# A change to a kernel

A Trainium2 kernel in Tile. Each change is traced through the code before it is run; then its result is given, and at the end why.

## The inputs

From the reference program:

~~~python
D_MODEL = 1024
BATCH = 1
SEQ = 256
DEPTH = 4
N_MIXERS = 3
MEM_LEN = 256
EPS = 1e-6
DA_HEADS = 8
DA_QK_DIM = 64
DA_V_DIM = 2 * DA_QK_DIM
Q_BLOCK = 128
REL_BUCKETS = 32
REL_MAX_DIST = 128
HG_EXPAND = 128
HG_HEADS = D_MODEL // HG_EXPAND
HG_V_DIM = D_MODEL // HG_HEADS
HG_CHUNK = 64
SG_CHUNK = 128
SG_GROUPS = 8
SG_WIDTH = D_MODEL
SG_GROUP_DIM = SG_WIDTH // SG_GROUPS
CA_HEADS = 4
CA_HEAD_DIM = D_MODEL // CA_HEADS
D_FF = int(math.ceil(8 * D_MODEL / 3 / 256)) * 256
N_A = (DEPTH + 2) // 3
N_B = (DEPTH + 1) // 3
N_C = DEPTH // 3
kernel_name = "hybrid_diffattn_hgrn2_gmlp_trunk"
_drawn_inputs = setup_inputs
def setup_inputs(seed: int = 0) -> dict:
    key = jax.random.key(seed)
    k = jax.random.split(key, 32)
    f32 = jnp.float32
    def nrm(kk, shape, scale):
        return jax.random.normal(kk, shape, f32) * scale
    def gain(kk, shape):
        return 1.0 + nrm(kk, shape, 0.02)
    D = D_MODEL
    return {
        "x": nrm(k[0], (BATCH, SEQ, D), 1.0),
        "mem": nrm(k[1], (BATCH, MEM_LEN, D), 1.0),
        "rel_bias": nrm(k[2], (DA_HEADS, REL_BUCKETS), 0.5),
        "norm_mix": gain(k[3], (DEPTH, D)),
        "norm_cross": gain(k[4], (DEPTH, D)),
        "norm_ffn": gain(k[5], (DEPTH, D)),
        "norm_mem": gain(k[6], (D,)),
        "norm_final": gain(k[7], (D,)),
        "da_w_in": nrm(k[8], (N_A, D, 3 * D), D ** -0.5),
        "da_w_out": nrm(k[9], (N_A, D, D), D ** -0.5),
        "da_lq1": nrm(k[10], (N_A, DA_QK_DIM), 0.1),
        "da_lk1": nrm(k[11], (N_A, DA_QK_DIM), 0.1),
        "da_lq2": nrm(k[12], (N_A, DA_QK_DIM), 0.1),
        "da_lk2": nrm(k[13], (N_A, DA_QK_DIM), 0.1),
        "da_subln": gain(k[14], (N_A, DA_V_DIM)),
        "hg_w_in": nrm(k[15], (N_B, D, 4 * D), D ** -0.5),
        "hg_w_out": nrm(k[16], (N_B, D, D), D ** -0.5),
        "hg_lower_bounds": nrm(k[17], (DEPTH, HG_HEADS * HG_EXPAND), 0.5),
        "hg_onorm": gain(k[18], (N_B, HG_V_DIM)),
        "sg_w_in": nrm(k[19], (N_C, D, 2 * SG_WIDTH), D ** -0.5),
        "sg_w_out": nrm(k[20], (N_C, SG_WIDTH, D), SG_WIDTH ** -0.5),
        "sg_vnorm": gain(k[21], (N_C, SG_WIDTH)),
        "sg_w_s": nrm(k[22], (N_C, SG_GROUPS, SG_CHUNK, SG_CHUNK), SG_CHUNK ** -0.5),
        "sg_b_s": 1.0 + nrm(k[23], (N_C, SG_GROUPS, SG_CHUNK), 0.1),
        "ca_w_q": nrm(k[24], (DEPTH, D, D), D ** -0.5),
        "ca_w_kv": nrm(k[25], (DEPTH, D, 2 * D), D ** -0.5),
        "ca_w_o": nrm(k[26], (DEPTH, D, D), D ** -0.5),
        "ffn_w_gu": nrm(k[27], (DEPTH, D, 2 * D_FF), D ** -0.5),
        "ffn_w_down": nrm(k[28], (DEPTH, D_FF, D), D_FF ** -0.5),
    }
def setup_inputs(seed=0):
    import zlib
    import numpy as np
    out = dict(_drawn_inputs(seed))
    spreads = {}
    factors = {'norm_cross': 8.0,
     'norm_mem': 8.0,
     'norm_final': 2.861,
     'da_subln': 2.945,
     'hg_lower_bounds': 4.333,
     'hg_onorm': 6.032,
     'sg_vnorm': 8.0}
    for name, (base, spread) in spreads.items():
        noise = np.random.default_rng([zlib.crc32(name.encode()), seed]).standard_normal(out[name].shape)
        drawn = base * np.exp(spread * noise) if base else spread * noise
        out[name] = __import__('jax').numpy.asarray(drawn.astype(out[name].dtype))
    for name, factor in factors.items():
        out[name] = (out[name] * factor).astype(out[name].dtype)
    return out
~~~

## The kernel

This version passes the check below. Parts that the changes do not touch are left out, as marked.

~~~python
import math
from contextlib import ExitStack
import numpy as np
import concourse.bass as bass
import concourse.tile as tile
from concourse import mybir
from concourse._compat import with_exitstack
F32 = mybir.dt.float32
F32R = mybir.dt.float32r
U8 = mybir.dt.uint8
AF = mybir.ActivationFunctionType
ALU = mybir.AluOpType
AX = mybir.AxisListType
P = 128
D = 1024
S = 256
DEPTH = 4
# ... lines 18 to 21 left out
N_RAW, N_SPL = 3, 3
# ... lines 23 to 33 left out
    runs, lo = [], 0
# ... lines 35 to 39 left out
def level_masks():
# ... lines 41 to 43 left out
    for e in range(7):
        half = 1 << e
        out.append((s // (2 * half) == t // (2 * half)) & ((s // half) % 2 == 0) & ((t // half) % 2 == 1))
    return np.ascontiguousarray(np.stack(out, 1).astype(np.float32))
class Trunk:
    def __init__(self, ctx, tc, a, out):
        self.tc, self.nc, self.a, self.out = tc, tc.nc, a, out
        pool = lambda name, **kw: ctx.enter_context(tc.tile_pool(name=name, **kw))
        self.pc = pool("const", bufs=1)
# ... lines 53 to 60 stand in the diff
        self.plan = []
    def slab(self, i, shape, dt=F32, name=None):
        return self.pslab.tile(shape, dt, tag=f"S{i}", name=name)
    def small(self, shape, name, dt=F32, bufs=None):
        return self.psm.tile(shape, dt, name=name, tag=name, bufs=bufs)
    def ps(self, name="ps"):
        return self.pps.tile([P, 512], F32, tag="ps", name=name)
    def plan_block(self, w, cols, nk):
        self.plan.append(len(self.units))
        for u in range(nk // 2):
            self.units.append((w, cols, u))
    def load_to(self, n):
        nc = self.nc
        while self.n_load < min(n, len(self.units)):
            w, cols, u = self.units[self.n_load]
            width = sum(c for _, c in cols)
            r = self.pw.tile([P, 2, width], F32, tag="raw", bufs=N_RAW, name="wraw")
            o = 0
            for c0, cw in cols:
                nc.sync.dma_start(
                    out=r[:, :, o : o + cw],
                    in_=w[u * 256 : (u + 1) * 256, c0 : c0 + cw].rearrange("(k p) n -> p k n", p=P),
                )
                o += cw
            self.raw[self.n_load] = r
            self.n_load += 1
# ... lines 87 to 104 left out
    def block(self, xh, xl, nk, mode, done, width=1024):
# ... lines 106 to 113 left out
        acc = {}
        def mm(key, k, kk, wh, wl, parts):
            first, last = k == 0, k == nk - 1
            if key not in acc:
                acc[key] = self.pacc.tile([P, 512], F32, tag="acc", name="acc")
# ... lines 119 to 159 left out
    def act_split(self, hi, lo, src, g=None):
        nc = self.nc
        if g is None:
            nc.scalar.copy(hi, src)
            nc.vector.tensor_tensor(lo, src, hi.bitcast(F32), op=ALU.subtract)
        else:
            nc.scalar.activation(hi, src, AF.Copy, scale=g)
            nc.vector.scalar_tensor_tensor(lo, src, g, hi.bitcast(F32), op0=ALU.mult, op1=ALU.subtract)
    def transpose_split(self, src, hi, lo, chunks, gain):
        nc = self.nc
        for c in range(0, len(chunks), 2):
            ps = self.ps("pst")
            two = chunks[c : c + 2]
            for i, (cs, _) in enumerate(two):
                for t in range(2):
                    nc.tensor.transpose(
                        ps[:, i * 256 + t * P : i * 256 + (t + 1) * P], src[:, t, cs * P : (cs + 1) * P], self.ident
                    )
            if gain is None:
                c0 = two[0][1]
                n = len(two)
                self.act_split(
# ... lines 182 to 184 left out
            else:
                for i, (_, cd) in enumerate(two):
                    self.act_split(hi[:, cd, :], lo[:, cd, :], ps[:, i * 256 : (i + 1) * 256], gain(cd))
    def power(self, out, ss, n):
        nc = self.nc
        nc.vector.tensor_scalar(out, ss, 1.0 / n, EPS, op0=ALU.mult, op1=ALU.add)
        nc.gpsimd.tensor_tensor(out, out, self.mhalf[:, : out.shape[1]], op=ALU.pow)
    def sumsq(self, acc, src):
        junk = self.small([P, 512], "junk", bufs=1)
# ... lines 194 to 206 stand in the diff
        nc, a, tc = self.nc, self.a, self.tc
# ... lines 208 to 220 stand in the diff
        nc.scalar.dma_start(out=g2[16:18, :], in_=a["da_subln"])
        nc.scalar.dma_start(out=g2[18:19, :], in_=a["hg_onorm"])
        self.ones = self.pc.tile([P, P], F32, name="ones")
# ... lines 224 to 226 left out
        self.masks = self.pc.tile([P, 8, P], U8, name="masks")
        mf = self.slab(7, [P, 8, P], name="masksf")
        nc.scalar.dma_start(out=mf, in_=a["c_masks"])
        nc.gpsimd.tensor_copy(self.masks, mf)
        self.G = self.pc.tile([P, P + 19], F32, name="G")
        ps = self.ps("psg")
        nc.tensor.transpose(ps[:, :P], g1, self.ident)
        nc.tensor.transpose(ps[:, P : P + 19], g2, self.ident[:19, :19])
# ... lines 235 to 244 left out
        m = self.small([P, 8], "lbm", bufs=1)
        nc.vector.tensor_reduce(m, lbr.rearrange("p l c -> p c l"), axis=AX.X, op=ALU.max)
        e = self.small([P, 4, 8], "lbe", bufs=1)
        nc.vector.tensor_tensor(e, lbr, m.unsqueeze(1).to_broadcast([P, 4, 8]), op=ALU.subtract)
        nc.scalar.activation(e, e, AF.Exp)
        z = self.small([P, 8], "lbz", bufs=1)
        nc.vector.tensor_reduce(z, e.rearrange("p l c -> p c l"), axis=AX.X, op=ALU.add)
        nc.vector.reciprocal(z, z)
        sm = self.small([P, 2, 8], "lbs", bufs=1)
        nc.vector.tensor_tensor(sm, e[:, 0:2, :], z.unsqueeze(1).to_broadcast([P, 2, 8]), op=ALU.mult)
        self.lb = self.pc.tile([P, 2, 8], F32, name="lb")
# ... lines 256 to 265 stand in the diff
        nc.vector.tensor_reduce(ls, pr.rearrange("p a l d -> p (a l) d"), axis=AX.X, op=ALU.add)
        nc.scalar.activation(ls, ls, AF.Exp)
        self.lam = self.pc.tile([P, 2], F32, name="lam")
        self.gsub = self.pc.tile([P, 2], F32, name="gsub")
        nc.vector.tensor_tensor(self.lam, ls[:, 0:2], ls[:, 2:4], op=ALU.subtract)
        for j in range(2):
            li = 0.8 - 0.6 * math.exp(-0.3 * (3 * j))
            nc.vector.tensor_scalar_add(self.lam[:, j : j + 1], self.lam[:, j : j + 1], li)
# ... lines 274 to 280 stand in the diff
            nc.gpsimd.tensor_copy(tb[:, 255 - hi : 256 - lo], rel[:, b : b + 1].to_broadcast([8, n]))
        self.tbd = self.pd.tile([8, 384], F32, name="tbd")
# ... lines 283 to 288 stand in the diff
                self.sumsq(ss[:, t, n : n + 1], self.mem[:, t, n * 512 : (n + 1) * 512])
        st = self.small([P, 2], "sst", bufs=2)
        nc.vector.tensor_reduce(st, ss, axis=AX.X, op=ALU.add)
        r = self.small([P, 2], "rstd", bufs=2)
        self.power(r, st, D)
        for t in range(2):
            nc.vector.tensor_scalar_mul(self.mem[:, t], self.mem[:, t], r[:, t : t + 1])
        self.mh = self.slab(0, [P, 8, 256], F32R, name="mh")
        self.ml = self.slab(1, [P, 8, 256], F32R, name="ml")
        self.transpose_split(self.mem, self.mh, self.ml, [(c, c) for c in range(8)], self.g_mem)
    def begin_norm(self, pair, gain):
        self.xh = self.slab(pair, [P, 8, 256], F32R, name="xh")
        self.xl = self.slab(pair + 1, [P, 8, 256], F32R, name="xl")
        self.xss = self.small([P, 2, 2], "ss", bufs=2)
        self.xgain = gain
    def norm_half(self, n):
        for t in range(2):
            self.sumsq(self.xss[:, t, n : n + 1], self.x[:, t, n * 512 : (n + 1) * 512])
        self.transpose_split(self.x, self.xh, self.xl, [(c, c) for c in range(4 * n, 4 * n + 4)], self.xgain)
        if n == 1:
            st = self.small([P, 2], "sst", bufs=2)
            self.nc.vector.tensor_reduce(st, self.xss, axis=AX.X, op=ALU.add)
            self.rstd = self.small([P, 2], "rstd", bufs=2)
            self.power(self.rstd, st, D)
    def into_x(self, pair, gain):
# ... lines 314 to 316 left out
        def done(t, n, ps):
            xs = self.x[:, t, n * 512 : (n + 1) * 512]
            nc.vector.tensor_tensor(xs, ps, xs, op=ALU.add)
            if t == 1:
                if gain is not None:
# ... lines 322 to 325 left out
    def final_half(self, n):
        nc = self.nc
        if n == 0:
            self.xss = self.small([P, 2, 2], "ss", bufs=2)
        for t in range(2):
            self.sumsq(self.xss[:, t, n : n + 1], self.x[:, t, n * 512 : (n + 1) * 512])
        if n == 1:
            st = self.small([P, 2], "sst", bufs=2)
            nc.vector.tensor_reduce(st, self.xss, axis=AX.X, op=ALU.add)
            r = self.small([P, 2], "rstd", bufs=2)
            self.power(r, st, D)
            y = self.slab(9, [P, 2, D], name="y")
            for t in range(2):
                for n in range(2):
                    c = slice(n * 512, (n + 1) * 512)
                    nc.vector.scalar_tensor_tensor(
                        y[:, t, c], self.x[:, t, c], r[:, t : t + 1], self.gfin[:, c], op0=ALU.mult, op1=ALU.mult
                    )
                    nc.sync.dma_start(
                        out=self.out[0].rearrange("(t p) d -> p t d", p=P)[:, t, c], in_=y[:, t, c]
                    )
# ... lines 347 to 374 stand in the diff
        xh, xl = self.chunks(self.xh), self.chunks(self.xl)
        rstd = self.rstd
        def done_k(b, ps):
            nc.vector.tensor_tensor(
                kt[:, 2 * b : 2 * b + 2, :], ps.rearrange("p (c t) -> p c t", c=2),
                self.rb.unsqueeze(1).to_broadcast([P, 2, 256]), op=ALU.mult,
            )
        def done_q(b, ps):
# ... lines 383 to 443 stand in the diff
        nc = self.nc
# ... lines 445 to 451 stand in the diff
            nc.tensor.matmul(ps, lhsT=flip, rhs=rev[:, h : h + 2, :], start=True, stop=True)
# ... lines 453 to 470 stand in the diff
                    c = slice((hp * 2 + h) * P, (hp * 2 + h + 1) * P)
                    nc.vector.scalar_tensor_tensor(
                        ov[:, h, t, :], pv[:, h, t, :], r[:, i : i + 1], times[:, t, c], op0=ALU.mult, op1=ALU.mult
                    )
        self.transpose_split(o, oh, ol, [(2 * hp, 2 * hp), (2 * hp + 1, 2 * hp + 1)], lambda c: gain)
    def hgrn2(self, l, fill):
        nc = self.nc
        rstd = self.rstd
        xh, xl = self.chunks(self.xh), self.chunks(self.xl)
        q = self.slab(9, [P, 8, 256], name="hq")
        f = self.slab(10, [P, 8, 256], name="hf")
# ... lines 482 to 488 stand in the diff
        def done_g(t, n, ps):
            nc.scalar.activation(g[:, t, n * 512 : (n + 1) * 512], ps, AF.Silu, scale=rstd[:, t : t + 1])
        def done_f(b, ps):
            fs = f[:, 2 * b : 2 * b + 2, :]
            nc.vector.tensor_tensor(
                fs, ps.rearrange("p (c t) -> p c t", c=2), self.rb.unsqueeze(1).to_broadcast([P, 2, 256]), op=ALU.mult
            )
            nc.scalar.activation(fs, fs, AF.Sigmoid)
            for c in (2 * b, 2 * b + 1):
                nc.vector.tensor_scalar(
                    f[:, c, :], f[:, c, :], self.lb[:, 1, c : c + 1], self.lb[:, 0, c : c + 1], op0=ALU.mult, op1=ALU.add
                )
            nc.vector.tensor_scalar(kk[:, 2 * b : 2 * b + 2, :], fs, -1.0, 1.0, op0=ALU.mult, op1=ALU.add)
        def done_q(b, ps):
            qs = q[:, 2 * b : 2 * b + 2, :]
            nc.vector.tensor_tensor(
# ... lines 505 to 556 stand in the diff
            pso = self.ps("pso")
            for i in range(2):
                h = 2 * hp + i
                oo = i * 256
                hv = slice(h * P, (h + 1) * P)
                nc.tensor.matmul(pso[:, oo : oo + P], lhsT=A[:, 0, h, :], rhs=v[:, 0, hv], start=True, stop=True)
                nc.tensor.matmul(pso[:, oo + P : oo + 256], lhsT=A01[:, h, :], rhs=v[:, 0, hv], start=True, stop=False)
                nc.tensor.matmul(pso[:, oo + P : oo + 256], lhsT=A[:, 1, h, :], rhs=v[:, 1, hv], start=False, stop=True)
            if hp == 0:
                oh = self.slab(10, [P, 8, 256], F32R, name="oh")
                ol = self.slab(11, [P, 8, 256], F32R, name="ol")
            self.heads_out(o, pso, hp, oh, ol, self.g_on, g)
        fill()
        self.block(self.chunks(oh), self.chunks(ol), 8, "A", self.into_x(5, self.g_cross(l)))
    def sgu(self, l, fill):
        nc, a = self.nc, self.a
        rstd = self.rstd
        xh, xl = self.chunks(self.xh), self.chunks(self.xl)
        u = self.slab(9, [P, 8, 256], name="su")
        v = self.slab(10, [P, 2, D], name="sv")
# ... lines 577 to 582 left out
        nc.gpsimd.affine_select(
            out=w, in_=w, compare_op=ALU.is_ge, fill=0.0, base=0, pattern=[[0, 8], [-1, P]], channel_multiplier=1
        )
        for hq in range(2):
            ps = self.ps("psw")
            for i in range(4):
                nc.tensor.transpose(ps[:, i * P : (i + 1) * P], w[:, hq * 4 + i, :], self.ident)
            nc.scalar.copy(wT[:, hq * 4 : hq * 4 + 4, :], ps.rearrange("p (g t) -> p g t", g=4))
        ss = self.small([P, 2, 2], "vss", bufs=1)
        def done_v(t, n, ps):
            vs = v[:, t, n * 512 : (n + 1) * 512]
# ... lines 594 to 604 stand in the diff
        rv = self.small([P, 2], "vr", bufs=1)
        self.power(rv, st, D)
# ... lines 607 to 615 stand in the diff
                gi = 2 * gp + i
                for t in range(2):
# ... lines 618 to 621 left out
                nc.vector.scalar_tensor_tensor(
                    y[:, gi, :].rearrange("p (t s) -> p t s", t=2),
                    ps[:, i * 256 : (i + 1) * 256].rearrange("p (t s) -> p t s", t=2),
                    self.g_v(gi),
# ... lines 626 to 660 stand in the diff
            nc.vector.tensor_tensor(mx, mx, nsc, op=ALU.mult)
            for t in range(2):
                nc.scalar.activation(
                    e[:, t, :], ps[:, t * 256 : (t + 1) * 256], AF.Exp,
                    bias=mx[:, t : t + 1], scale=sc[:, t : t + 1], accum_out=sm[:, t : t + 1],
                )
            nc.vector.reciprocal(sm, sm)
            for t in range(2):
                nc.vector.tensor_scalar_mul(e[:, t, :], e[:, t, :], sm[:, t : t + 1])
            pst = self.ps("pse")
            for m in range(2):
                for t in range(2):
# ... lines 673 to 689 stand in the diff
        nc = self.nc
        rstd = self.rstd
# ... lines 692 to 694 left out
        xh, xl = self.chunks(self.xh), self.chunks(self.xl)
        c0 = 0
        for bi, w in enumerate(self.FFN_COLS):
            h = tmp[:, bi % 2]
            def done(t, n, ps):
                hs = h[:, t, :w]
                if n == 0:
                    nc.scalar.activation(hs, ps[:, :w], AF.Silu, scale=rstd[:, t : t + 1])
                else:
                    nc.vector.scalar_tensor_tensor(hs, ps[:, :w], rstd[:, t : t + 1], hs, op0=ALU.mult, op1=ALU.mult)
            self.block(xh, xl, 8, "A", done, width=2 * w)
# ... lines 706 to 712 left out
        last = l == DEPTH - 1
        if last:
            self.gfin = self.pslab.tile([P, D], F32, tag="S2", name="gfin")
            nc.scalar.dma_start(out=self.gfin, in_=self.a["norm_final"].partition_broadcast(P))
        self.block(
            lambda k: hh[k // 8][:, k % 8, :], lambda k: hl[k // 8][:, k % 8, :], DFF // P, "A",
            self.into_x(5, None if last else self.g_mix(l + 1)),
        )
    def make_plan(self):
        a = self.a
        full = [(0, 1024)]
# ... lines 724 to 746 stand in the diff
                self.plan_block(a["ffn_w_gu"][l], [(c0, w), (DFF + c0, w)], 8)
                c0 += w
# ... lines 749 to 765 stand in the diff
    ctx.enter_context(tc.nc.allow_non_contiguous_dma(reason="broadcast and transposed small loads"))
    Trunk(ctx, tc, args, out).run()
_INS = [
    "x", "mem", "rel_bias", "norm_mix", "norm_cross", "norm_ffn", "norm_mem", "norm_final",
    "da_w_in", "da_w_out", "da_lq1", "da_lk1", "da_lq2", "da_lk2", "da_subln",
    "hg_w_in", "hg_w_out", "hg_lower_bounds", "hg_onorm",
    "sg_w_in", "sg_w_out", "sg_vnorm", "sg_w_s", "sg_b_s",
    "ca_w_q", "ca_w_kv", "ca_w_o", "ffn_w_gu", "ffn_w_down",
]
def build(shapes):
# ... lines 776 to 780 left out
    out = nc.dram_tensor("out_0_dram", (1, S, D), F32, kind="ExternalOutput").ap()
# ... lines 782 to 784 left out
def constants():
    return {"c_ident": np.eye(P, dtype=np.float32), "c_flip": np.eye(P, dtype=np.float32)[::-1].copy(), "c_masks": level_masks()}
# ... lines 787 to 793 left out
~~~

## The check

Each version is built for the chip and then run in the instruction-level simulator with its race detector on. The run must end, and the outputs must be finite and agree with the reference within bounds. A version can fail by a data race, a semaphore race, a deadlock, NaN or inf, wrong values, a read of memory that it has not written, or a refusal by the build. The simulator fills memory that was never written with NaN and refuses most reads of bytes that still belong to an earlier tile. Tile gives a tile its slot at its first write; tiles of one tag take their slots in the order in which the code first writes them, while other ready work may be reordered; a deadlock over slots is found when the kernel is built.

## Change 1, to the kernel above

~~~diff
--- before.py
+++ after.py
@@ -53,8 +53,8 @@
         self.pslab = pool("slab", bufs=1)
         self.pw = pool("w", bufs=1)
         self.psm = pool("small", bufs=4)
-        self.pacc = pool("acc", bufs=5, space=bass.MemoryType.PSUM)
-        self.pps = pool("ps", bufs=3, space=bass.MemoryType.PSUM)
+        self.pacc = pool("acc", bufs=4, space=bass.MemoryType.PSUM)
+        self.pps = pool("ps", bufs=4, space=bass.MemoryType.PSUM)
         self.pd = pool("scratch", bufs=1, space=bass.MemoryType.DRAM)
         self.units, self.n_load, self.n_split, self.n_used = [], 0, 0, 0
         self.raw, self.spl = {}, {}
@@ -194,13 +194,13 @@
         self.nc.scalar.activation(junk[:, : src.shape[1]], src, AF.Square, accum_out=acc)
     def rows(self, rstd):
         nc = self.nc
-        dg = self.small([P, 2, P], "dg", bufs=1)
+        rb = self.small([P, 256], "rb", bufs=1)
+        dg = rb.rearrange("p (t d) -> p t d", t=2)
         ps = self.ps("psr")
         for t in range(2):
             nc.vector.tensor_scalar_mul(dg[:, t, :], self.ident, rstd[:, t : t + 1])
         for t in range(2):
             nc.tensor.matmul(ps[:, t * P : (t + 1) * P], lhsT=self.ones, rhs=dg[:, t, :], start=True, stop=True)
-        rb = self.small([P, 256], "rb", bufs=1)
         nc.vector.tensor_copy(rb, ps[:, :256])
         return rb
     def consts(self):
@@ -208,13 +208,15 @@
         self.ident = self.pc.tile([P, P], F32, name="ident")
         nc.sync.dma_start(out=self.ident, in_=a["c_ident"])
         self.x = self.pc.tile([P, 2, D], F32, name="x")
-        self.mem = self.slab(9, [P, 2, D], name="mem")
-        nc.sync.dma_start(out=self.x, in_=a["x"][0].rearrange("(t p) d -> p t d", p=P))
+        for n in range(2):
+            for t in range(2):
+                nc.sync.dma_start(
+                    out=self.x[:, t, n * 512 : (n + 1) * 512], in_=a["x"][0, t * P : (t + 1) * P, n * 512 : (n + 1) * 512]
+                )
         gx = [a["norm_mix"], a["norm_cross"], a["norm_ffn"], a["hg_lower_bounds"]]
         g1 = self.slab(10, [P, P], name="g1")
         for i, g in enumerate(gx):
             nc.scalar.dma_start(out=g1[i * 32 : (i + 1) * 32, :], in_=g.rearrange("l (c p) -> (l c) p", p=P))
-        nc.sync.dma_start(out=self.mem, in_=a["mem"][0].rearrange("(t p) d -> p t d", p=P))
         g2 = self.slab(11, [19, P], name="g2")
         nc.scalar.dma_start(out=g2[0:8, :], in_=a["norm_mem"].rearrange("(c p) -> c p", p=P))
         nc.scalar.dma_start(out=g2[8:16, :], in_=a["sg_vnorm"].rearrange("l (c p) -> (l c) p", p=P))
@@ -256,10 +258,12 @@
         nc.vector.tensor_tensor(self.lb[:, 0, :], sm[:, 0, :], sm[:, 1, :], op=ALU.add)
         nc.vector.tensor_tensor(self.lb[:, 0, :], self.lb[:, 0, :], sm[:, 0, :], op=ALU.subtract)
         nc.vector.tensor_scalar(self.lb[:, 1, :], self.lb[:, 0, :], -1.0, 1.0, op0=ALU.mult, op1=ALU.add)
-        lq = self.small([P, 4, 2, 64], "lq", bufs=1)
+        st = self.slab(8, [P, 1280], name="start")
+        self.flip = st[:, 1152:1280]
+        lq = st[:, 0:512].rearrange("p (a l d) -> p a l d", a=4, l=2)
         for i, n in enumerate(("da_lq1", "da_lk1", "da_lq2", "da_lk2")):
             nc.scalar.dma_start(out=lq[:, i], in_=a[n].partition_broadcast(P))
-        pr = self.small([P, 2, 2, 64], "lqp", bufs=1)
+        pr = st[:, 512:768].rearrange("p (a l d) -> p a l d", a=2, l=2)
         for i in range(2):
             nc.vector.tensor_tensor(pr[:, i], lq[:, 2 * i], lq[:, 2 * i + 1], op=ALU.mult)
         ls = self.small([P, 4], "lqs", bufs=1)
@@ -274,7 +278,7 @@
             nc.vector.tensor_scalar_mul(self.gsub[:, j : j + 1], self.g_sub[:, j : j + 1], 1.0 - li)
         rel = self.small([8, BUCKETS], "rel", bufs=1)
         nc.scalar.dma_start(out=rel, in_=a["rel_bias"])
-        tb = self.small([8, 384], "tb", bufs=1)
+        tb = st[:8, 768:1152]
         nc.gpsimd.memset(tb[:, 256:384], NEG)
         for b, lo, hi in bucket_runs():
             n = hi - lo + 1
@@ -283,6 +287,8 @@
         nc.scalar.dma_start(out=self.tbd, in_=tb)
     def memory(self):
         nc = self.nc
+        self.mem = self.slab(3, [P, 2, D], name="mem")
+        nc.scalar.dma_start(out=self.mem, in_=self.a["mem"][0].rearrange("(t p) d -> p t d", p=P))
         ss = self.small([P, 2, 2], "ss", bufs=2)
         for t in range(2):
             for n in range(2):
@@ -347,28 +353,25 @@
     def chunks(self, h):
         return lambda k: h[:, k, :]
     def mem_k(self, l):
-        nc = self.nc
-        self.kT = getattr(self, "kT", {})
-        kt = self.kT[l] = self.slab(2 + l % 2, [P, 8, 256], name=f"kT{l}")
+        kh = self.slab(2, [P, 8, 256], F32R, name=f"kh{l}")
+        kl = self.slab(4, [P, 8, 256], F32R, name=f"kl{l}")
+        self.kT = (kh, kl)
         def done(b, ps):
-            nc.scalar.copy(kt[:, 2 * b : 2 * b + 2, :], ps.rearrange("p (c t) -> p c t", c=2))
+            c = slice(2 * b, 2 * b + 2)
+            self.act_split(kh[:, c, :], kl[:, c, :], ps.rearrange("p (c t) -> p c t", c=2))
         self.block(self.chunks(self.mh), self.chunks(self.ml), 8, "B", done)
     def mem_v(self, l):
-        nc = self.nc
-        v = self.vm = self.slab(4, [P, 2, D], name=f"vm{l}")
+        vh = self.slab(3, [P, 2, D], F32R, name=f"vh{l}")
+        vl = self.slab(13, [P, 2, D], F32R, name=f"vl{l}")
+        self.vm = (vh, vl)
         def done(t, n, ps):
-            nc.scalar.copy(v[:, t, n * 512 : (n + 1) * 512], ps)
+            c = slice(n * 512, (n + 1) * 512)
+            self.act_split(vh[:, t, c], vl[:, t, c], ps)
         self.block(self.chunks(self.mh), self.chunks(self.ml), 8, "A", done)
-    def head_norm(self, o_ps, o, ss, hs, n_per):
-        pass
     def diff_attention(self, l, fill):
         nc, j = self.nc, l // 3
         rel = lambda c: self.rstd[:, c : c + 1]
         bias = self.slab(12, [P, NH, 256], name="bias")
-        if l == 0:
-            self.make_bias(bias)
-        else:
-            nc.scalar.dma_start(out=bias, in_=self.biasd)
         v = self.slab(11, [P, 2, D], name="dv")
         kt = self.slab(10, [P, 8, 256], name="dk")
         qt = self.slab(9, [P, 8, 256], name="dq")
@@ -383,61 +386,92 @@
             nc.scalar.copy(qt[:, 2 * b : 2 * b + 2, :], ps.rearrange("p (c t) -> p c t", c=2))
         def done_v(t, n, ps):
             nc.scalar.mul(v[:, t, n * 512 : (n + 1) * 512], ps, rstd[:, t : t + 1])
-        self.block(xh, xl, 8, "A", done_v)
         self.rb = self.rows(rstd)
         self.block(xh, xl, 8, "B", done_k)
         sc = self.small([P, 2], "dsc", bufs=1)
         nc.vector.tensor_scalar_mul(sc, rstd, 0.125)
         self.block(xh, xl, 8, "B", done_q)
-        e_all = self.slab(14, [P, 2, 2, 384], name="de")
-        at_all = self.slab(5, [P, 2, 2, 384], name="dat")
+        if l == 0:
+            self.make_bias(bias)
+        else:
+            nc.scalar.dma_start(out=bias, in_=self.biasd)
+        aT1 = self.slab(13, [P, 8, 256], name="daT1")
+        aT0 = self.slab(14, [P, 8, P], name="daT0")
+        s0 = self.small([P, 4, 2, 2], "ds0", bufs=1)
+        tiles = ((0, P), (1, 256))
+        for hp in range(4):
+            e_all = self.slab(7 + hp % 2, [P, 1536], name="de")
+            e = (
+                e_all[:, 0:512].rearrange("p (h c m) -> p h c m", h=2, c=2),
+                e_all[:, 512:1536].rearrange("p (h c m) -> p h c m", h=2, c=2),
+            )
+            lg0 = self.ps("pl0")
+            mx = self.small([P, 2, 4], "dmx", bufs=3)
+            sm = self.small([P, 2, 2, 2], "dsm", bufs=3)
+            for i in range(2):
+                h = 2 * hp + i
+                lg1 = self.ps("pl1")
+                for c in range(2):
+                    r = slice(c * 64, (c + 1) * 64)
+                    o0 = i * 256 + c * P
+                    nc.tensor.matmul(lg0[:, o0 : o0 + P], lhsT=qt[r, h, 0:P], rhs=kt[r, h, 0:P], start=True, stop=True)
+                    nc.tensor.matmul(
+                        lg1[:, c * 256 : (c + 1) * 256], lhsT=qt[r, h, P:256], rhs=kt[r, h, :], start=True, stop=True
+                    )
+                nc.vector.scalar_tensor_tensor(
+                    e[0][:, i], lg0[:, i * 256 : (i + 1) * 256].rearrange("p (c m) -> p c m", c=2), sc[:, 0:1],
+                    bias[:, h, P:256].unsqueeze(1).to_broadcast([P, 2, P]), op0=ALU.mult, op1=ALU.add,
+                )
+                nc.vector.scalar_tensor_tensor(
+                    e[1][:, i], lg1.rearrange("p (c m) -> p c m", c=2), sc[:, 1:2],
+                    bias[:, h, :].unsqueeze(1).to_broadcast([P, 2, 256]), op0=ALU.mult, op1=ALU.add,
+                )
+            for t, _ in tiles:
+                nc.vector.tensor_reduce(
+                    mx[:, t, :], e[t].rearrange("p h c m -> p (h c) m"), axis=AX.X, op=ALU.max, negate=True
+                )
+            for t, _ in tiles:
+                for i in range(2):
+                    for c in range(2):
+                        k = i * 2 + c
+                        nc.scalar.activation(
+                            e[t][:, i, c], e[t][:, i, c], AF.Exp, bias=mx[:, t, k : k + 1], accum_out=sm[:, t, i, c : c + 1]
+                        )
+            nc.vector.tensor_copy(s0[:, hp], sm[:, :, :, 0])
+            co = self.small([P, 2, 2], "dco", bufs=3)
+            nc.vector.reciprocal(co, sm[:, :, :, 1])
+            nc.vector.scalar_tensor_tensor(co, co, self.lam[:, j : j + 1], s0[:, hp], op0=ALU.mult, op1=ALU.mult)
+            for t, w in tiles:
+                for i in range(2):
+                    nc.vector.scalar_tensor_tensor(
+                        e[t][:, i, 0], e[t][:, i, 1], co[:, t, i : i + 1], e[t][:, i, 0], op0=ALU.mult, op1=ALU.subtract
+                    )
+            pt0, pt1 = self.ps("pat0"), self.ps("pat1")
+            for i in range(2):
+                nc.tensor.transpose(pt0[:, i * P : (i + 1) * P], e[0][:, i, 0], self.ident)
+                for b in range(2):
+                    o0 = i * 256 + b * P
+                    nc.tensor.transpose(pt1[:, o0 : o0 + P], e[1][:, i, 0, b * P : (b + 1) * P], self.ident)
+            c = slice(2 * hp, 2 * hp + 2)
+            nc.scalar.copy(aT0[:, c, :], pt0[:, :256].rearrange("p (h q) -> p h q", h=2))
+            nc.scalar.copy(aT1[:, c, :], pt1.rearrange("p (h q) -> p h q", h=2))
+        self.block(xh, xl, 8, "A", done_v)
+        if l == 0:
+            self.memory()
         o = self.slab(6, [P, 2, D], name="do")
-        oh = self.slab(7, [P, 8, 256], F32R, name="oh")
-        ol = self.slab(8, [P, 8, 256], F32R, name="ol")
         for hp in range(4):
             pso = self.ps("pso")
-            for h in (2 * hp, 2 * hp + 1):
-                e = e_all[:, h % 2]
-                lg = [self.ps("pl0"), self.ps("pl1")]
-                for c in range(2):
-                    r = slice(c * 64, (c + 1) * 64)
-                    nc.tensor.matmul(lg[c][:, 0:128], lhsT=qt[r, h, 0:128], rhs=kt[r, h, 0:128], start=True, stop=True)
-                    nc.tensor.matmul(lg[c][:, 128:384], lhsT=qt[r, h, 128:256], rhs=kt[r, h, :], start=True, stop=True)
-                mx = self.small([P, 2, 2], "dmx", bufs=3)
-                sm = self.small([P, 2, 2], "dsm", bufs=3)
-                for c in range(2):
-                    nc.vector.scalar_tensor_tensor(
-                        e[:, c, 0:128], lg[c][:, 0:128], sc[:, 0:1], bias[:, h, 128:256], op0=ALU.mult, op1=ALU.add
-                    )
-                    nc.vector.scalar_tensor_tensor(
-                        e[:, c, 128:384], lg[c][:, 128:384], sc[:, 1:2], bias[:, h, :], op0=ALU.mult, op1=ALU.add
-                    )
-                nc.vector.tensor_reduce(mx[:, :, 0], e[:, :, 0:128], axis=AX.X, op=ALU.max, negate=True)
-                nc.vector.tensor_reduce(mx[:, :, 1], e[:, :, 128:384], axis=AX.X, op=ALU.max, negate=True)
-                for c in range(2):
-                    for t, cs in ((0, slice(0, 128)), (1, slice(128, 384))):
-                        nc.scalar.activation(
-                            e[:, c, cs], e[:, c, cs], AF.Exp, bias=mx[:, c, t : t + 1], accum_out=sm[:, c, t : t + 1]
-                        )
-                nc.vector.reciprocal(sm, sm)
-                nc.vector.tensor_scalar_mul(sm[:, 1, :], sm[:, 1, :], self.lam[:, j : j + 1])
-                at = at_all[:, 0, h % 2]
-                atT = at_all[:, 1, h % 2]
-                for t, cs in ((0, slice(0, 128)), (1, slice(128, 384))):
-                    nc.vector.tensor_scalar_mul(e[:, 1, cs], e[:, 1, cs], sm[:, 1, t : t + 1])
-                    nc.vector.scalar_tensor_tensor(
-                        at[:, cs], e[:, 0, cs], sm[:, 0, t : t + 1], e[:, 1, cs], op0=ALU.mult, op1=ALU.subtract
-                    )
-                pst = self.ps("pat")
-                for b in range(3):
-                    nc.tensor.transpose(pst[:, b * P : (b + 1) * P], at[:, b * P : (b + 1) * P], self.ident)
-                nc.scalar.copy(atT, pst[:, :384])
-                oo = (h % 2) * 256
+            for i in range(2):
+                h = 2 * hp + i
+                oo = i * 256
                 hv = slice(h * P, (h + 1) * P)
-                nc.tensor.matmul(pso[:, oo : oo + P], lhsT=atT[:, 0:P], rhs=v[:, 0, hv], start=True, stop=True)
-                nc.tensor.matmul(pso[:, oo + P : oo + 256], lhsT=atT[:, P : 2 * P], rhs=v[:, 0, hv], start=True, stop=False)
-                nc.tensor.matmul(pso[:, oo + P : oo + 256], lhsT=atT[:, 2 * P :], rhs=v[:, 1, hv], start=False, stop=True)
-            self.heads_out(o, pso, hp, oh, ol, self.gsub[:, j : j + 1], None)
+                nc.tensor.matmul(pso[:, oo : oo + P], lhsT=aT0[:, h, :], rhs=v[:, 0, hv], start=True, stop=True)
+                nc.tensor.matmul(pso[:, oo + P : oo + 256], lhsT=aT1[:, h, 0:P], rhs=v[:, 0, hv], start=True, stop=False)
+                nc.tensor.matmul(pso[:, oo + P : oo + 256], lhsT=aT1[:, h, P:256], rhs=v[:, 1, hv], start=False, stop=True)
+            if hp == 0:
+                oh = self.slab(7, [P, 8, 256], F32R, name="oh")
+                ol = self.slab(8, [P, 8, 256], F32R, name="ol")
+            self.heads_out(o, pso, hp, oh, ol, self.gsub[:, j : j + 1], None, s0[:, hp])
         fill()
         self.block(self.chunks(oh), self.chunks(ol), 8, "A", self.into_x(5, self.g_cross(l)))
     def make_bias(self, bias):
@@ -445,7 +479,7 @@
         rev = self.slab(14, [P, NH, 256], name="biasrev")
         src = bass.AP(self.tbd.tensor, self.tbd.offset, [[1, P], [384, NH], [1, 256]])
         nc.scalar.dma_start(out=rev, in_=src)
-        flip = self.small([P, P], "flip", bufs=1)
+        flip = self.flip
         nc.scalar.dma_start(out=flip, in_=self.a["c_flip"])
         for h in range(0, NH, 2):
             ps = self.ps("psb")
@@ -453,18 +487,26 @@
             nc.scalar.copy(bias[:, h : h + 2, :], ps.rearrange("p (h m) -> p h m", h=2))
         self.biasd = self.pd.tile([P, NH, 256], F32, name="biasd")
         nc.scalar.dma_start(out=self.biasd, in_=bias)
-    def heads_out(self, o, pso, hp, oh, ol, gain, times):
+    def heads_out(self, o, pso, hp, oh, ol, gain, times, s0=None):
         nc = self.nc
         ov = o[:, :, hp * 256 : (hp + 1) * 256].rearrange("p t (h d) -> p h t d", h=2)
         pv = pso.rearrange("p (h t d) -> p h t d", h=2, t=2)
         ss = self.small([P, 4], "hss", bufs=2)
-        for i in range(4):
-            self.sumsq(ss[:, i : i + 1], pso[:, i * P : (i + 1) * P])
+        for h in range(2):
+            for t in range(2):
+                self.sumsq(ss[:, t * 2 + h : t * 2 + h + 1], pv[:, h, t, :])
+        if s0 is not None:
+            rs = self.small([P, 4], "hrs", bufs=2)
+            nc.vector.reciprocal(rs, s0.rearrange("p t h -> p (t h)"))
+            for _ in range(2):
+                nc.vector.tensor_tensor(ss, ss, rs, op=ALU.mult)
         r = self.small([P, 4], "hr", bufs=2)
         self.power(r, ss, P)
+        if s0 is not None:
+            nc.vector.scalar_tensor_tensor(r, r, -1.0, rs, op0=ALU.mult, op1=ALU.mult)
         for h in range(2):
             for t in range(2):
-                i = h * 2 + t
+                i = t * 2 + h
                 if times is None:
                     nc.vector.tensor_scalar_mul(ov[:, h, t, :], pv[:, h, t, :], r[:, i : i + 1])
                 else:
@@ -482,7 +524,7 @@
         kk = self.slab(11, [P, 8, 256], name="hk")
         sfx = self.slab(12, [P, 8, 256], name="hs")
         v = self.slab(14, [P, 2, D], name="hv")
-        g = self.slab(2, [P, 2, D], name="hg")
+        g = self.slab(3, [P, 2, D], name="hg")
         nc.gpsimd.memset(sfx, 1.0)
         def done_v(t, n, ps):
             nc.scalar.mul(v[:, t, n * 512 : (n + 1) * 512], ps, rstd[:, t : t + 1])
@@ -505,52 +547,54 @@
                 qs, ps.rearrange("p (c t) -> p c t", c=2), self.rb.unsqueeze(1).to_broadcast([P, 2, 256]), op=ALU.mult
             )
             nc.scalar.activation(qs, qs, AF.Silu)
-        self.block(xh, xl, 8, "A", done_v)
-        self.block(xh, xl, 8, "A", done_g)
         self.rb = self.rows(rstd)
         self.block(xh, xl, 8, "B", done_q)
         self.block(xh, xl, 8, "B", done_f)
-        qe = self.slab(5, [P, 8, 256], name="qe")
-        ke = self.slab(6, [P, 8, 256], name="ke")
+        qe = self.slab(4, [P, 8, 256], name="qe")
+        ke = self.slab(13, [P, 8, 256], name="ke")
         nc.gpsimd.memset(qe, 0.0)
         nc.gpsimd.memset(ke, 0.0)
         A = self.slab(7, [P, 2, 8, P], name="hA")
         A01 = self.slab(8, [P, 8, P], name="hA01")
         nc.gpsimd.memset(A, 0.0)
-        def scores(qs, ks, lev):
+        def scores(qs, ks, lev, hq):
             for t in range(2):
-                for hq in range(2):
+                ps = self.ps("psa")
+                for i in range(4):
+                    h = hq * 4 + i
+                    ts = slice(t * P, (t + 1) * P)
+                    nc.tensor.matmul(ps[:, i * P : (i + 1) * P], lhsT=ks[:, h, ts], rhs=qs[:, h, ts], start=True, stop=True)
+                nc.vector.copy_predicated(
+                    A[:, t, hq * 4 : hq * 4 + 4, :],
+                    self.masks[:, lev, :].unsqueeze(1).to_broadcast([P, 4, P]),
+                    ps.rearrange("p (h t) -> p h t", h=4),
+                )
+        for hq in range(2):
+            scores(q, kk, 0, hq)
+        for lev in range(8):
+            half = 1 << lev
+            nb = 256 // (2 * half)
+            for hq in range(2):
+                view = lambda x: x[:, hq * 4 : hq * 4 + 4].rearrange("p h (b s e) -> p (h b) s e", s=2, e=half)
+                fv, sv, qv, kv, qev, kev = (view(x) for x in (f, sfx, q, kk, qe, ke))
+                nc.vector.tensor_tensor(qev[:, :, 1, :], qv[:, :, 1, :], fv[:, :, 1, :], op=ALU.mult)
+                nc.gpsimd.tensor_tensor(kev[:, :, 0, :], kv[:, :, 0, :], sv[:, :, 0, :], op=ALU.mult)
+                if lev < 7:
+                    tot = fv[:, :, 1, half - 1 : half].to_broadcast([P, 4 * nb, half])
+                    nc.gpsimd.tensor_tensor(sv[:, :, 0, :], sv[:, :, 0, :], tot, op=ALU.mult)
+                    tot = fv[:, :, 0, half - 1 : half].to_broadcast([P, 4 * nb, half])
+                    nc.vector.tensor_tensor(fv[:, :, 1, :], fv[:, :, 1, :], tot, op=ALU.mult)
+                    scores(qe, ke, lev + 1, hq)
+                else:
                     ps = self.ps("psa")
                     for i in range(4):
                         h = hq * 4 + i
-                        ts = slice(t * P, (t + 1) * P)
-                        nc.tensor.matmul(ps[:, i * P : (i + 1) * P], lhsT=ks[:, h, ts], rhs=qs[:, h, ts], start=True, stop=True)
-                    nc.vector.copy_predicated(
-                        A[:, t, hq * 4 : hq * 4 + 4, :],
-                        self.masks[:, lev, :].unsqueeze(1).to_broadcast([P, 4, P]),
-                        ps.rearrange("p (h t) -> p h t", h=4),
-                    )
-        scores(q, kk, 0)
-        for lev in range(8):
-            half = 1 << lev
-            nb = 256 // (2 * half)
-            view = lambda x: x.rearrange("p h (b s e) -> p (h b) s e", s=2, e=half)
-            fv, sv, qv, kv, qev, kev = (view(x) for x in (f, sfx, q, kk, qe, ke))
-            nc.vector.tensor_tensor(qev[:, :, 1, :], qv[:, :, 1, :], fv[:, :, 1, :], op=ALU.mult)
-            nc.gpsimd.tensor_tensor(kev[:, :, 0, :], kv[:, :, 0, :], sv[:, :, 0, :], op=ALU.mult)
-            if lev < 7:
-                tot = fv[:, :, 1, half - 1 : half].to_broadcast([P, 8 * nb, half])
-                nc.gpsimd.tensor_tensor(sv[:, :, 0, :], sv[:, :, 0, :], tot, op=ALU.mult)
-                tot = fv[:, :, 0, half - 1 : half].to_broadcast([P, 8 * nb, half])
-                nc.vector.tensor_tensor(fv[:, :, 1, :], fv[:, :, 1, :], tot, op=ALU.mult)
-                scores(qe, ke, lev + 1)
-            else:
-                for hq in range(2):
-                    ps = self.ps("psa")
-                    for i in range(4):
-                        h = hq * 4 + i
-                        nc.tensor.matmul(ps[:, i * P : (i + 1) * P], lhsT=ke[:, h, 0:P], rhs=qe[:, h, P:256], start=True, stop=True)
+                        nc.tensor.matmul(
+                            ps[:, i * P : (i + 1) * P], lhsT=ke[:, h, 0:P], rhs=qe[:, h, P:256], start=True, stop=True
+                        )
                     nc.scalar.copy(A01[:, hq * 4 : hq * 4 + 4, :], ps.rearrange("p (h t) -> p h t", h=4))
+        self.block(xh, xl, 8, "A", done_v)
+        self.block(xh, xl, 8, "A", done_g)
         o = self.slab(9, [P, 2, D], name="ho")
         psos = []
         for hp in range(4):
@@ -594,11 +638,14 @@
             nc.scalar.activation(vs, ps, AF.Gelu, scale=rstd[:, t : t + 1])
             self.sumsq(ss[:, t, n : n + 1], vs)
         def done_u(b, ps):
-            us = u[:, 2 * b : 2 * b + 2, :]
+            c = slice(2 * b, 2 * b + 2)
+            us = u[:, c, :]
             nc.vector.tensor_tensor(
                 us, ps.rearrange("p (c t) -> p c t", c=2), self.rb.unsqueeze(1).to_broadcast([P, 2, 256]), op=ALU.mult
             )
             nc.scalar.activation(us, us, AF.Gelu)
+            nc.vector.tensor_tensor(y[:, c, :], y[:, c, :], us, op=ALU.mult)
+            self.act_split(oh[:, c, :], ol[:, c, :], y[:, c, :])
         self.block(xh, xl, 8, "A", done_v)
         st = self.small([P, 2], "vst", bufs=1)
         nc.vector.tensor_reduce(st, ss, axis=AX.X, op=ALU.add)
@@ -607,9 +654,6 @@
         for t in range(2):
             nc.vector.tensor_scalar_mul(v[:, t], v[:, t], rv[:, t : t + 1])
         self.rb = self.rows(rstd)
-        self.block(xh, xl, 8, "B", done_u)
-        oh = self.slab(7, [P, 8, 256], F32R, name="oh")
-        ol = self.slab(8, [P, 8, 256], F32R, name="ol")
         for gp in range(4):
             ps = self.ps("psm")
             for i in range(2):
@@ -626,35 +670,40 @@
                     bb[:, gi, :].unsqueeze(1).to_broadcast([P, 2, P]),
                     op0=ALU.mult, op1=ALU.add,
                 )
-            c = slice(2 * gp, 2 * gp + 2)
-            nc.vector.tensor_tensor(y[:, c, :], y[:, c, :], u[:, c, :], op=ALU.mult)
-            self.act_split(oh[:, c, :], ol[:, c, :], y[:, c, :])
+        oh = self.slab(7, [P, 8, 256], F32R, name="oh")
+        ol = self.slab(8, [P, 8, 256], F32R, name="ol")
+        self.block(xh, xl, 8, "B", done_u)
         fill()
         self.block(self.chunks(oh), self.chunks(ol), 8, "A", self.into_x(5, self.g_cross(l)))
-    def cross(self, l, fill):
-        nc = self.nc
-        rstd, kt, vm = self.rstd, self.kT[l], self.vm
-        qt = self.slab(9, [P, 8, 256], name="cq")
+    def cross(self, l):
+        nc = self.nc
+        rstd = self.rstd
+        kh, kl = self.kT
+        qh = self.slab(9, [P, 8, 256], F32R, name="cqh")
+        ql = self.slab(12, [P, 8, 256], F32R, name="cql")
         e_all = self.slab(10, [P, 4, 2, 256], name="ce")
-        eT_all = self.slab(11, [P, 4, 2, 256], name="ceT")
+        eh = self.slab(11, [P, 4, 2, 256], F32R, name="ceh")
+        el = self.slab(14, [P, 4, 2, 256], F32R, name="cel")
         sc = self.small([P, 2], "csc", bufs=1)
         nsc = self.small([P, 2], "cns", bufs=1)
         nc.vector.tensor_scalar_mul(sc, rstd, 0.0625)
         nc.vector.tensor_scalar_mul(nsc, rstd, -0.0625)
         def done_q(b, ps):
-            nc.scalar.copy(qt[:, 2 * b : 2 * b + 2, :], ps.rearrange("p (c t) -> p c t", c=2))
+            c = slice(2 * b, 2 * b + 2)
+            self.act_split(qh[:, c, :], ql[:, c, :], ps.rearrange("p (c t) -> p c t", c=2))
         self.block(self.chunks(self.xh), self.chunks(self.xl), 8, "B", done_q)
-        oh = self.slab(7, [P, 8, 256], F32R, name="oh")
-        ol = self.slab(8, [P, 8, 256], F32R, name="ol")
         for h in range(4):
-            e, eT = e_all[:, h], eT_all[:, h]
+            e = e_all[:, h]
             ps = self.ps("psl")
             for t in range(2):
+                n = 0
                 for d in range(2):
-                    nc.tensor.matmul(
-                        ps[:, t * 256 : (t + 1) * 256], lhsT=qt[:, 2 * h + d, t * P : (t + 1) * P], rhs=kt[:, 2 * h + d, :],
-                        start=d == 0, stop=d == 1,
-                    )
+                    for q_, k_ in ((qh, kh), (qh, kl), (ql, kh)):
+                        nc.tensor.matmul(
+                            ps[:, t * 256 : (t + 1) * 256], lhsT=q_[:, 2 * h + d, t * P : (t + 1) * P],
+                            rhs=k_[:, 2 * h + d, :], start=n == 0, stop=n == 5,
+                        )
+                        n += 1
             mx = self.small([P, 2], "cmx", bufs=3)
             sm = self.small([P, 2], "csm", bufs=3)
             nc.vector.tensor_reduce(mx, ps.rearrange("p (t m) -> p t m", t=2), axis=AX.X, op=ALU.max)
@@ -673,17 +722,24 @@
                     nc.tensor.transpose(
                         pst[:, m * 256 + t * P : m * 256 + (t + 1) * P], e[:, t, m * P : (m + 1) * P], self.ident
                     )
-            nc.scalar.copy(eT, pst.rearrange("p (m t) -> p m t", m=2))
+            self.act_split(eh[:, h], el[:, h], pst.rearrange("p (m t) -> p m t", m=2))
+        self.mem_v(l)
+        vh, vl = self.vm
+        oh = self.slab(7, [P, 8, 256], F32R, name="oh")
+        ol = self.slab(8, [P, 8, 256], F32R, name="ol")
+        for h in range(4):
             pso = self.ps("pso")
             for d in range(2):
+                c = slice((2 * h + d) * P, (2 * h + d + 1) * P)
+                n = 0
                 for m in range(2):
-                    c = slice((2 * h + d) * P, (2 * h + d + 1) * P)
-                    nc.tensor.matmul(
-                        pso[:, d * 256 : (d + 1) * 256], lhsT=vm[:, m, c], rhs=eT[:, m, :], start=m == 0, stop=m == 1
-                    )
+                    for v_, e_ in ((vh, eh), (vh, el), (vl, eh)):
+                        nc.tensor.matmul(
+                            pso[:, d * 256 : (d + 1) * 256], lhsT=v_[:, m, c], rhs=e_[:, h, m, :], start=n == 0, stop=n == 5
+                        )
+                        n += 1
             c = slice(2 * h, 2 * h + 2)
             self.act_split(oh[:, c, :], ol[:, c, :], pso.rearrange("p (c t) -> p c t", c=2))
-        fill()
         self.block(self.chunks(oh), self.chunks(ol), 8, "A", self.into_x(5, self.g_ffn(l)))
     FFN_COLS = [512] * 5 + [256]
     def ffn(self, l):
@@ -724,23 +780,17 @@
         def cols(w, *idx):
             for i in idx:
                 self.plan_block(w, [(i * 1024, 1024)], 8)
-        cols(a["ca_w_kv"][0], 0)
         for l in range(DEPTH):
             if l % 3 == 0:
-                cols(a["da_w_in"][l // 3], 2, 1, 0)
-                cols(a["ca_w_kv"][l], 1)
-                cols(a["da_w_out"][l // 3], 0)
+                cols(a["da_w_in"][l // 3], 1, 0, 2)
             elif l % 3 == 1:
-                cols(a["hg_w_in"][0], 2, 3, 0, 1)
-                cols(a["ca_w_kv"][l], 1)
-                cols(a["hg_w_out"][0], 0)
+                cols(a["hg_w_in"][0], 0, 1, 2, 3)
             else:
                 cols(a["sg_w_in"][0], 1, 0)
-                cols(a["ca_w_kv"][l], 1)
-                cols(a["sg_w_out"][0], 0)
+            cols(a["ca_w_kv"][l], 0)
+            cols((a["da_w_out"], a["hg_w_out"], a["sg_w_out"])[l % 3][l // 3], 0)
             cols(a["ca_w_q"][l], 0)
-            if l + 1 < DEPTH:
-                cols(a["ca_w_kv"][l + 1], 0)
+            cols(a["ca_w_kv"][l], 1)
             cols(a["ca_w_o"][l], 0)
             c0 = 0
             for w in self.FFN_COLS:
@@ -749,17 +799,15 @@
             self.plan_block(a["ffn_w_down"][l], full, DFF // P)
     def run(self):
         self.make_plan()
-        self.load_to(1)
         self.consts()
-        self.memory()
+        self.load_to(N_RAW)
         self.begin_norm(5, self.g_mix(0))
         self.norm_half(0)
         self.norm_half(1)
-        self.mem_k(0)
         for l in range(DEPTH):
             mixer = (self.diff_attention, self.hgrn2, self.sgu)[l % 3]
-            mixer(l, lambda: self.mem_v(l))
-            self.cross(l, (lambda: self.mem_k(l + 1)) if l + 1 < DEPTH else (lambda: None))
+            mixer(l, lambda: self.mem_k(l))
+            self.cross(l)
             self.ffn(l)
 @with_exitstack
 def trunk_kernel(ctx: ExitStack, tc: tile.TileContext, args, out):
~~~

### Trace

1. Inventory, in diff order.
 - Pools: `acc` goes from 5 to 4 and `ps` from 3 to 4, 8 banks in both versions.
 - `rows`: `dg` becomes a view of `rb`.
 - `consts`: x is loaded in four DMAs. `lq`, `pr`, `tb` and `flip` move into a slab S8 tile `start`.
 - `memory`: `mem` moves to S3.
 - `mem_k`, `mem_v`: split F32R pairs in S2/S4 and S3/S13.
 - `diff_attention`: logits are packed into `lg0`/`lg1`; attention is stored transposed in S13/S14; the V product follows later with `s0`.
 - `heads_out`: index `t * 2 + h`, plus an optional rescale.
 - `hgrn2`: g in S3, qe in S4, ke in S13, levels split by `hq`.
 - `sgu`: `done_u` runs last.
 - `cross`: three-term split products, with `mem_v` inside.
 - `make_plan` and `run`: reordered.

2. Does `acc` with 4 slots hold one block? `done(t, n, ps)` has 2×2 keys and `done(b, ps)` has b = 0..3, since `2 * b : 2 * b + 2` covers 8 chunks. Four tiles are open at once. The next block's first accumulator waits for a `done` of the block before it, and the printed `done` bodies need no later accumulator. The body of `block` is left out.

3. `rows`: dg[:, 0] is rb[:, 0:128] and dg[:, 1] is rb[:, 128:256]. Both are multiplied in, both matmuls read them, then `tensor_copy(rb, ps[:, :256])` overwrites. The copy reads the matmuls' output, so it cannot precede their reads. Closed.

4. The `start` tile: 0:512 is 4·2·64, 512:768 is 2·2·64, 768:1152 is the table and 1152:1280 is flip, all disjoint. `self.flip` is written by `nc.scalar.dma_start(out=flip, ...)` in `make_bias` before the matmul reads it. S8 is next taken by `e_all` at hp = 1, after `make_bias`. S7 held `masksf`, read only in `consts`. There is no cycle over these slots.

5. x arrives in quarters (t, n) in {0,1}², covering all 2×1024 columns. `mem` is written by DMA in `memory` before `sumsq`. `memory()` runs in layer 0 after the `done_v` block, before `fill()` calls `mem_k(0)`, which reads mh and ml. Closed.

6. Plan against use. Layer 0: w_in 1, 0, 2 meets done_k, done_q, done_v; then kv 0 in `fill`, w_out, w_q, kv 1 in `mem_v`, w_o. hgrn2: 0, 1, 2, 3 meets q, f, v, g. sgu: 1, 0 meets v, u. The orders agree.

7. Logits of the diff attention, hp = 0, i = 0. For c = 0, r = 0:64; for c = 1, r = 64:128. The writes are `lg0[:, o0 : o0 + P]` with o0 = 0, then 128, and `lg1[:, c * 256 : (c + 1) * 256]` at columns 0 and 256. i = 1 writes lg0 at 256 and 384. At hp = 3 the columns are the same. Columns are disjoint and every group is closed by start and stop, so the has_written bits do no harm.

8. Are two TensorE writes in one bank ordered here? The operands `qt[r, h, 0:P]` and `kt[r, h, 0:P]` have K = 64 and start at partition 0 for c = 0 and at 64 for c = 1. By the Trainium skill's page on TensorE, the row tile follows from the operands' start partition, and matmuls in distinct row groups run concurrently, starting about 4 ns apart. So c = 0 and c = 1 are different row tiles.

9. Which bank does each write? The removed lines had `lg = [self.ps("pl0"), self.ps("pl1")]` and wrote `lg[c]`: one bank per row tile. The new lg0 is one [P, 512] F32 tile, exactly one 2 KiB bank, and c = 0 and c = 1 both write it over all 128 output partitions. lg1 is shared the same way, 256 columns each.

10. Does anything separate them? The Trainium skill's PSUM page says different row tiles cannot access the same bank at once, that software must synchronise them, and that such a pair raises the collision error at 4 or more columns. Between two TensorE instructions Tile gives queue order only, which is not enough across row tiles. Issue order is lg0/c0, lg1/c0, lg0/c1, lg1/c1: the two lg1 writes have only a 128-column matmul of row group 64 between them, and no semaphore. lg1/c0 (row group 0) can still be streaming 256 columns when lg0/c1 and lg1/c1 (row group 64) start. The conflict stands, in layer 0's first hp and again in layer 3.

11. The arithmetic nearby. co = λ·s0/s1, then e0 ← e1·co − e0 = −s0·a. `heads_out` multiplies ss by 1/s0 twice and r by −1/s0, restoring sign and scale. `s0[:, hp]` is (t, h) and ss uses t·2+h. `k = i * 2 + c` matches "(h c)". Values agree.

12. The `ps` ring at hp = 0: lg0, lg1, lg1, pt0, then pt1 in lg0's slot, whose readers are earlier. No deadlock.

13. Slabs elsewhere. `do` in S6 is first written after `done_v` has read xl. hgrn2's qe (S4) and ke (S13) no longer displace xh and xl, which done_v and done_g read later. `mem_k(1)` takes S2 and S4 after qe's last matmul. cross takes S9–S12 and S14 after the mixer's last reads, and `vl` takes S13 after ke. `gfin` in S2 follows kh's last read.

14. sgu: y must be live while xh and xl are read. y's slab is in left-out lines, so it is not judged. The products in `cross` run n = 0..5 with start and stop right, K = 128 throughout, so one row group.

15. Space: slab 13 may be a new 8 KiB tag, while dg, lq, lqp, tb and flip free about 6 KiB. Left-out lines hold the rest, so no total can be formed.

16. Weighing: the one fault that follows from printed lines is the shared bank of lg0 and lg1 between row tiles 0 and 64, met in layer 0 before any output. Space and sgu's y stay unseen and weigh less. The forecast is a PSUM bank conflict reported as a race; a pass would need the checker to treat queue order as enough.

Verdict before the run: it fails with a data race (chance of passing: 32 in 100).

### Result

The version failed with a data race.

~~~text
PsumBankConflict: PSUM bank conflict (core 0): PE WRITE(pl0_725) and the earlier PE WRITE(pl0_725) both use PSUM bank 6, partitions 0-31, and nothing orders them: the earlier instruction is PE instruction #409 and engine PE is only synchronized with PE instructions through #406. PSUM collision: two Tensor Engine matmuls from different row tiles (stationary operands at SBUF partitions 0 and 64, tiling mode 64x128) write the same PSUM bank quadrant (partitions 0-127 and 0-127) without ordering. The PE array runs different row tiles of one tiling mode concurrently; on trn2 this is NRT error 1004 (PSUM_COLLISION) at 4 or more fp32 columns per matmul and silently wrong sums at 1-2 columns.
Prior Instruction I-729 :  PE Matmult wait:S[Activation_49]>=34 out=[dt.float32@pl0_725_set:[[512, 128], [1, 128]]] in=[dt.float32@dk_233_set:[[2048, 64], [1, 128]], dt.float32@dq_234_set:[[2048, 64], [1, 128]]] start_tensor_calc=True stop_tensor_calc=True tile_size=(64, 128) tile_position=(0, 0) 
Current Instruction I-731 :  PE Matmult out=[dt.float32@pl0_725_set+128:[[512, 128], [1, 128]]] in=[dt.float32@dk_233_set+131072:[[2048, 64], [1, 128]], dt.float32@dq_234_set+131072:[[2048, 64], [1, 128]]] start_tensor_calc=True stop_tensor_calc=True tile_size=(64, 128) tile_position=(64, 0)  update:S[PE_49]+=3
~~~

## Trying a fix

Steps 8 to 10 found this fault. I-729 and I-731 are the first head's c = 0 and c = 1 writes to lg0, pl0_725 in bank 6, from stationary partitions 0 and 64. lg1 repeats the slip. Each c needs its own bank, as the removed lines gave it.

~~~diff
--- before.py
+++ after.py
@@ -406,25 +406,20 @@
                 e_all[:, 512:1536].rearrange("p (h c m) -> p h c m", h=2, c=2),
             )
-            lg0 = self.ps("pl0")
             mx = self.small([P, 2, 4], "dmx", bufs=3)
             sm = self.small([P, 2, 2, 2], "dsm", bufs=3)
             for i in range(2):
                 h = 2 * hp + i
-                lg1 = self.ps("pl1")
+                lg = [self.ps("pl0"), self.ps("pl1")]
                 for c in range(2):
                     r = slice(c * 64, (c + 1) * 64)
-                    o0 = i * 256 + c * P
-                    nc.tensor.matmul(lg0[:, o0 : o0 + P], lhsT=qt[r, h, 0:P], rhs=kt[r, h, 0:P], start=True, stop=True)
-                    nc.tensor.matmul(
-                        lg1[:, c * 256 : (c + 1) * 256], lhsT=qt[r, h, P:256], rhs=kt[r, h, :], start=True, stop=True
-                    )
-                nc.vector.scalar_tensor_tensor(
-                    e[0][:, i], lg0[:, i * 256 : (i + 1) * 256].rearrange("p (c m) -> p c m", c=2), sc[:, 0:1],
-                    bias[:, h, P:256].unsqueeze(1).to_broadcast([P, 2, P]), op0=ALU.mult, op1=ALU.add,
-                )
-                nc.vector.scalar_tensor_tensor(
-                    e[1][:, i], lg1.rearrange("p (c m) -> p c m", c=2), sc[:, 1:2],
-                    bias[:, h, :].unsqueeze(1).to_broadcast([P, 2, 256]), op0=ALU.mult, op1=ALU.add,
-                )
+                    nc.tensor.matmul(lg[c][:, 0:P], lhsT=qt[r, h, 0:P], rhs=kt[r, h, 0:P], start=True, stop=True)
+                    nc.tensor.matmul(lg[c][:, P:384], lhsT=qt[r, h, P:256], rhs=kt[r, h, :], start=True, stop=True)
+                for c in range(2):
+                    nc.vector.scalar_tensor_tensor(
+                        e[0][:, i, c], lg[c][:, 0:P], sc[:, 0:1], bias[:, h, P:256], op0=ALU.mult, op1=ALU.add
+                    )
+                    nc.vector.scalar_tensor_tensor(
+                        e[1][:, i, c], lg[c][:, P:384], sc[:, 1:2], bias[:, h, :], op0=ALU.mult, op1=ALU.add
+                    )
             for t, _ in tiles:
                 nc.vector.tensor_reduce(
~~~

Each logit bank is now written by one row tile, 128 plus 256 columns out of 512. A slot passes to another row tile only after the Vector reads of its earlier tile, so an ordering exists. Two heads open four tiles in turn, each freed by its own reads, so the four-slot ring should not deadlock. The layout of e is unchanged. The risk left is a second fault in the later mixers or the bounds, which the first failure hid; it weighs moderately. Chance of passing: 85 in 100.

The patched version passed the check.

The run confirms the cure in the simulator; the patched version was not run on a chip. `lg[c]` gives each row tile its own bank. Six `ps` tiles per `hp` now share the four slots in place of five, so waits for a free slot may be added. It gives up packing two heads' first-half logits in `lg0`: four logit tiles and eight Vector adds per `hp` replace three and four. The forecast's "only after the Vector reads" is too narrow: slots of `pt0` and `pt1` are freed by `nc.scalar.copy`.

## Why change 1 failed

The deciding rule is in the message and in the Trainium skill's PSUM page: different row tiles may not write one bank at the same time, and software must order them. Queue order does not, and disjoint columns do not help. Before change 1, `lg[c]` kept one row tile to a bank. A chip would be harmed: the page measures error 1004 for such writes at 4 or more columns. This kernel on a chip: not run.

The trace in hindsight. Steps 8 to 10 decided it, with the right cause and place. One claim is unsupported: step 12's "pt1 in lg0's slot" holds for a strict ring, but the printed lines do not fix which free slot is taken. Step 10's `lg1` pair is the same fault by the code, though the message names only the `lg0` pair; the patch removes both. Steps 2, 14 and 15 rested on left-out lines. The patched version passes, so the check finds no failure from sgu's `y` or from space, neither of which the patch touches.

To carry over. When matmuls of K below 128 are packed into fewer PSUM tiles, list for each bank the start partitions of the operands of the matmuls that write it; two different row tiles of one tiling mode that write the same 32-partition quadrant of one bank need a wait or an explicit drain between them, or a bank each, disjoint columns notwithstanding.
